# A change to a kernel

A Trainium2 kernel in raw Bass. Each change is traced through the code before it is run; then its result is given, and at the end why.

## The inputs

From the reference program:

~~~python
D_MODEL = 1024
BATCH = 1
SEQ = 4096
DEPTH = 1
CHUNK = 64
HEAD_DIM = 64
A_Q_HEADS = 8
A_KV_HEADS = 2
A_GROUP = A_Q_HEADS // A_KV_HEADS
A_WINDOW = 128
A_BACK_CHUNKS = A_WINDOW // CHUNK - 1
A_WIDTH = A_Q_HEADS * HEAD_DIM
A_KV_WIDTH = A_KV_HEADS * HEAD_DIM
B_HEADS = 8
B_BACK_CHUNKS = 8
B_MAX_REL = 128
B_WIDTH = B_HEADS * HEAD_DIM
N_BRANCHES = 2
ROT_DIM = HEAD_DIM // 4
ROPE_THETA = 500000.0
EPS = 1e-5
NEG_INF = -1e30
IN_SPLITS = [A_WIDTH, A_KV_WIDTH, A_KV_WIDTH, A_WIDTH,
             B_WIDTH, B_WIDTH, B_WIDTH, B_WIDTH,
             D_MODEL, D_MODEL]
IN_TOTAL = int(sum(IN_SPLITS))
kernel_name = "hybrid_swa_sink_chunked_relpos_block"
_drawn_inputs = setup_inputs
def setup_inputs(seed: int = 0) -> dict:
    key = jax.random.key(seed)
    ks = jax.random.split(key, 12)
    f32 = jnp.float32
    x = jax.random.normal(ks[0], (BATCH, SEQ, D_MODEL), f32)
    norm_g = 1.0 + 0.02 * jax.random.normal(ks[1], (DEPTH, D_MODEL), f32)
    w_in = jax.random.normal(ks[2], (DEPTH, D_MODEL, IN_TOTAL), f32) * D_MODEL ** -0.5
    a_sinks = 0.5 * jax.random.normal(ks[3], (DEPTH, A_Q_HEADS), f32)
    b_rel_bias = 0.1 * jax.random.normal(ks[4], (DEPTH, B_HEADS, 2 * B_MAX_REL + 1), f32)
    w_br_a = jax.random.normal(ks[5], (DEPTH, A_WIDTH, D_MODEL), f32) * A_WIDTH ** -0.5
    w_br_b = jax.random.normal(ks[6], (DEPTH, B_WIDTH, D_MODEL), f32) * B_WIDTH ** -0.5
    gate_bias = 0.02 * jax.random.normal(ks[7], (DEPTH, N_BRANCHES, D_MODEL), f32)
    w_out = jax.random.normal(ks[8], (DEPTH, D_MODEL, D_MODEL), f32) * D_MODEL ** -0.5
    final_g = 1.0 + 0.02 * jax.random.normal(ks[9], (D_MODEL,), f32)
    return {"x": x, "norm_g": norm_g, "w_in": w_in, "a_sinks": a_sinks,
            "b_rel_bias": b_rel_bias, "w_br_a": w_br_a, "w_br_b": w_br_b,
            "gate_bias": gate_bias, "w_out": w_out, "final_g": final_g}
def setup_inputs(seed=0):
    import zlib
    import numpy as np
    out = dict(_drawn_inputs(seed))
    spreads = {}
    factors = {'norm_g': 8.0, 'a_sinks': 8.0, 'b_rel_bias': 8.0, 'gate_bias': 8.0, 'final_g': 2.85}
    for name, (base, spread) in spreads.items():
        noise = np.random.default_rng([zlib.crc32(name.encode()), seed]).standard_normal(out[name].shape)
        drawn = base * np.exp(spread * noise) if base else spread * noise
        out[name] = __import__('jax').numpy.asarray(drawn.astype(out[name].dtype))
    for name, factor in factors.items():
        out[name] = (out[name] * factor).astype(out[name].dtype)
    return out
~~~

## The kernel

This version passes the check below. Parts that the changes do not touch are left out, as marked.

~~~python
import concourse.bass as bass
from concourse import mybir
import numpy as np
FP32 = mybir.dt.float32
FP32R = mybir.dt.float32r
BF16 = mybir.dt.bfloat16
ALU = mybir.AluOpType
ACT = mybir.ActivationFunctionType
AX = mybir.AxisListType
P = 128
D = 1024
KT = D // P
SEQ = 4096
BLK = 512
TT = BLK // P
NBLK = SEQ // BLK
HD = 64
PAIRS = 4
SETS = 2 * PAIRS
CHUNK = 64
A_KEYS = 2 * P
B_KEYS = 5 * P
B_HALF = B_KEYS // 2
BACK = B_KEYS // P - 1
NEG = -1e30
EPS = 1e-5
SCALE = HD ** -0.5
ORDER = [0, 4, 1, 5, 2, 6, 3, 7]
POS = {s: n for n, s in enumerate(ORDER)}
A_TURNS = [[(0, 0), (1, 0)], [(0, 1), (1, 1)], [(0, 2), (1, 2)], [(0, 3), (1, 3), (0, -1), (1, -1)]]
B_TURNS = [[(0, -1)], [(1, -1)], [(0, 0)], [(1, 0)], [(0, -2)], [(1, -2)], [(0, 1)], [(1, 1)],
           [(0, -3), (1, -3)], [(0, 2), (1, 2)], [(0, -4), (1, -4), (0, 3), (1, 3)]]
A_BURSTS = [[0], [1], [2], [3, -1]]
B_BURSTS = [[-1], [0], [-2], [1], [-3], [2], [-4, 3]]
A_OUT = (0, 1, 1, 0)
B_OUT = (0, 1, 0, 1, 0, 0, 1, 0, 0, 1, 0)
RING = 4
def turns_of(s):
    return A_TURNS if s < PAIRS else B_TURNS
def bursts_of(s):
    return A_BURSTS if s < PAIRS else B_BURSTS
# ... lines 42 to 65 left out
AHEAD = 3
HALVES = 2
O_TILES = KT // HALVES
V_BANK = 1
SQUARED_AT = (4, 5, 8, 10)
SPREAD_AT = 12
BROADCAST_AT = 17
NORMED_AT = 18
TILES = weight_tiles()
NW = len(TILES)
assert NW % 2 == 0 and len(set(TILES)) == NW
O_BANKED = 2
A_BEATS = "T0 F G T1 V0 F H D T2 V1 S0 F E0 T3 V2 F S1 V3 F E1 F F S2 F E2 F F S3 F E3 F"
B_BEATS = "F T0 F G T1 F H D T2 V0 F T3 F T4 V1 S0 F T5 E0 F T6 V2 S1 F T7 E1 F T8 V3 S2 F T9 E2 V4 S3 T10 F E3 V5 F V6"
BEATS_QUARTERS = 12
NORM_AFTER = 4
EARLY = 1
ROW_PARTS = 4
SPLIT_AT = (3, 1)
KEPT = range(PAIRS - 1, SETS)
QUARTERS = 4
def block_plan():
    plan = []
    def tile(name, n):
        i = TILES.index((name, n))
        return [[("mm", i, c)] for c in range(QUARTERS - 1)] + [[("mm", i, QUARTERS - 1), ("job", name, n)]]
    def tiles(first, last):
        return [g for t in TILES[TILES.index(first):TILES.index(last) + 1] for g in tile(*t)]
    q, v, k4 = tile("q", 0), tile("v", 0), tile("k", 4)
# ... lines 95 to 171 left out
        half, kk = divmod(e, O_TILES)
# ... lines 173 to 199 left out
PLAN = block_plan()
def check_plan():
    assert [step[1] for step in PLAN if step[:1] == ("mm",) and step[2] == 0] == list(range(NW))
USES_ACC = ("job", "turn_v", "rope_k", "rope", "norm")
check_plan()
def numbered(steps, kinds):
    return {step: n for n, step in enumerate(s for s in steps if s[0] in kinds)}
BRANCH = (("job", "ya"), ("job", "yb"))
JOB = numbered([s for s in PLAN if s[:2] not in BRANCH], USES_ACC)
NJOB = len(JOB)
def accumulators():
    where, used, tiles, open_ = {}, [0, 0], 0, False
    for step in PLAN:
        if step[0] == "mm" and TILES[step[1]][0] not in ("br", "o", "vt"):
            if step[2]:
                continue
            job_, bank_, open_ = ("job", *TILES[step[1]]), tiles % 2, True
            tiles += 1
        elif step[0] == "job" and step in JOB:
            open_ = False
            continue
        elif step[0] == "claim_o":
            job_, bank_ = step, step[1]
        elif step[0] == "claim_v":
            job_, bank_ = step, V_BANK
        elif step in JOB:
            job_, bank_ = step, (tiles - 1 - open_) % 2
        else:
            continue
        where[job_] = (bank_, used[bank_])
        used[bank_] += 1
    assert tiles % 2 == 0
    return where, used
WHERE, ON_BANK = accumulators()
ROPE_NO = numbered(PLAN, ("rope_k", "rope"))
NROPE = PAIRS + 1
KEEP_NO = numbered(PLAN, ("keep_k", "keep_v"))
NKEEP = len(KEEP_NO)
NUNIT = 2 * SETS * TT
NTILE = SETS * TT
def turn_table(first):
    no, on = {}, [0, 0]
    for step in PLAN:
        if step[0] == "turn_p" and segments(step[1], step[2], first):
            engine = (A_OUT if step[1] < PAIRS else B_OUT)[step[2]]
            on[engine] += 1
            no[step[1:]] = (len(no), engine, on[engine])
    assert len(no) % RING == 0
    return no, on
FIRST_TURN, FIRST_ON = turn_table(True)
TURN, TURN_ON = turn_table(False)
# ... lines 251 to 254 left out
def check_ring():
    for first, table in ((True, FIRST_TURN), (False, TURN)):
        done, at_ = {}, {}
        for i, step in enumerate(PLAN):
            if step[0] == "values":
                for turn in turns_for(step[1], step[2], first):
                    done[turn] = i
            elif step[0] == "turn_p":
                at_[step[1:]] = i
        order = list(table)
        for k, turn in enumerate(order):
            assert k < RING or done[order[k - RING]] < at_[turn], (first, turn)
check_ring()
def program(nc, x, x_t, w, near, far, sinks, norm_g, final_g, gate_b, rope_tab, perm, eye, out):
    off = [(nc.sbuf_base + 63) // 64 * 64]
    def at(name, shape, dt, offset):
        return nc.alloc_sbuf_tensor_at(name, shape, dt, offset=offset)
    def sb(name, shape, dt=FP32):
        size = int(np.prod(shape[1:])) * (2 if dt == BF16 else 4)
        here = off[0]
        off[0] += (size + 63) // 64 * 64
        return at(name, shape, dt, here)
    h_hi = sb("h_hi", [P, KT, BLK], FP32R)
    h_lo = sb("h_lo", [P, KT, BLK], FP32R)
    w_raw = [sb(f"w_raw{i}", [P, KT * P]) for i in range(2)]
    w_hi = [sb(f"w_hi{i}", [P, KT * P], FP32R) for i in range(2)]
    w_lo = [sb(f"w_lo{i}", [P, KT * P], FP32R) for i in range(2)]
    k_b = sb("k_b", [P, PAIRS, 2 * BLK])
    v_b = sb("v_b", [P, 2 * TT, PAIRS * P])
    k_a = sb("k_a", [P, P + BLK])
    v_a = sb("v_a", [P, 1 + TT, P])
    q_at = off[0]
    q = [sb(f"q{i}", [P, BLK]) for i in range(2)]
# ... lines 288 to 341 left out
    acc = [nc.alloc_psum_tensor(f"acc{i}", [P, BLK], FP32) for i in range(2)]
    sc = [nc.alloc_psum_tensor(f"sc{i}", [P, 2, BLK], FP32) for i in range(2)]
    ps_pt = nc.alloc_psum_tensor("ps_pt", [P, BLK], FP32)
    ps_o = nc.alloc_psum_tensor("ps_o", [P, BLK], FP32)
# ... lines 346 to 350 left out
    sem = nc.alloc_semaphore
# ... lines 352 to 355 left out
    w_in = [sem(f"w_in{i}") for i in range(2)]
    w_hi_done = sem("w_hi_done")
    w_split = sem("w_split")
    w_half_used = sem("w_half_used")
    acc_full = sem("acc_full")
    acc_free = [sem(f"acc_free{i}") for i in range(2)]
    y_full = sem("y_full")
# ... lines 363 to 395 left out
    m_hi_done = sem("m_hi_done")
    m_done = sem("m_done")
    kept = sem("kept")
    x_came = [sem(f"x_came{i}") for i in range(2)]
    x_ssq = sem("x_ssq")
    x_var = sem("x_var")
    x_rstd = sem("x_rstd")
# ... lines 403 to 411 left out
    zeroed = sem("zeroed")
    c_dve = sem("c_dve")
    N_CONSTS = 6
    ADDED = HALVES * TT - O_BANKED
    def x_tile(b, t):
        return rows[:, t, :] if isinstance(b, int) and b == 0 else x_in[t % 2][:, :]
    def xt_part(i):
        return slice(i * (KT // 2), (i + 1) * (KT // 2))
    def half_tile(half):
        return slice(half * (KT // 2) * P, (half + 1) * (KT // 2) * P)
    def split_at(step):
        half = SPLIT_AT.index(step[2])
        return step[1] + 2 - half, half
    def wait_full(eng, b, step):
        eng.wait_ge(acc_full, b * NJOB + (JOB[step] + 1))
    def wait_freed(eng, b, step):
        bank_, k = WHERE[step]
        eng.wait_ge(acc_free[bank_], b * ON_BANK[bank_] + (k + 1))
    def bank(step):
        return acc[WHERE[step][0]]
    def free(step):
        return acc_free[WHERE[step][0]]
    def tile_no(b, s, t):
        return b * NTILE + (POS[s] * TT + t)
# ... lines 436 to 443 left out
    def head_no(s, hh):
        return s + PAIRS * hh if s < PAIRS else 2 * (s - PAIRS) + hh
    def a_begin(first, t):
        return P if first and t == 0 else CHUNK
    def wait_tile_loaded(eng, b, n):
        eng.wait_ge(w_in[n % 2], 16 * (b * (NW // 2) + (n // 2 + 1)))
    def early_half(n):
        name, idx = TILES[n]
        return name != "br" and not (name == "o" and idx % O_TILES == O_TILES - 1)
    NEARLY = sum(early_half(n) for n in range(NW))
    def wait_tile_used(eng, b, n, half):
        if n < 0:
            b, n = b - 1, n + NW
        name, idx = TILES[n]
        if name == "br":
            eng.wait_ge(y_full, b * (2 * KT) + (2 * idx + half + 1))
        elif half == 0 and early_half(n):
            eng.wait_ge(w_half_used, b * NEARLY + (sum(early_half(i) for i in range(n)) + 1))
        elif name == "vt":
            eng.wait_ge(v_used, b * O_TILES + (idx + 1))
        elif name == "o":
            part_, kk = divmod(idx, O_TILES)
            if kk == O_TILES - 1:
                eng.wait_ge(o_full, b * (HALVES * TT) + TT * (part_ + 1))
            else:
                eng.wait_ge(o_used, b * (KT - HALVES) + (part_ * (O_TILES - 1) + kk + 1))
        else:
            wait_full(eng, b, ("job", name, idx))
# ... lines 472 to 479 left out
    def turn_wait(eng, b, turn):
        if isinstance(b, int) and b == 0:
            _, engine, n = FIRST_TURN[turn]
            eng.wait_ge(pt_out[engine], n)
        else:
            _, engine, n = TURN[turn]
            eng.wait_ge(pt_out[engine], b * TURN_ON[engine] + (n + FIRST_ON[engine] - TURN_ON[engine]))
    def ring(first, turn):
        return probs_t[(FIRST_TURN if first else TURN)[turn][0] % RING]
    def wait_kept(eng, b, kind, s):
        eng.wait_ge(kept, (b - 1) * NKEEP + (KEEP_NO[(kind, s)] + 1))
    def blocks(eng, body):
        body(0, True, False)
        with eng.Fori(1, NBLK - 1) as b:
            body(b, False, False)
        body(NBLK - 1, False, True)
    blk = nc.Block()
    with blk as block:
        @block.sync
        def _(sp):
            def load_w(b, n):
                if n >= NW:
                    b, n = b + 1, n - NW
                g = b * NW + n
                if not (isinstance(b, int) and g < 2):
                    sp.wait_ge(w_split, 2 * g - 2)
                sp.dma_start(w_raw[n % 2][:, :], w[n]).then_inc(w_in[n % 2], 16)
            def load_x(b, t):
                sp.dma_start(x_in[t % 2][:, :], x[bass.ds(b * BLK + t * P, P), :]).then_inc(x_came[t % 2], 16)
            def load_xt(b, i):
                sp.dma_start(xt[:, xt_part(i), :],
                             x_t[bass.ds(b, 1), :, xt_part(i), :].rearrange("a p k t -> (a p) k t")).then_inc(xt_in[i], 16)
            def load_rows(b, part_):
                c = slice(part_ * (D // ROW_PARTS), (part_ + 1) * (D // ROW_PARTS))
                sp.dma_start(rows[:, :, c],
                             x[bass.ds(b * BLK, BLK), c].rearrange("(t p) d -> p t d", p=P)).then_inc(rows_in[part_], 16)
            def store(b, t):
                sp.wait_ge(o_done, b * TT + (t + 1))
                sp.dma_start(out[bass.ds(b * BLK + t * P, P), :], rows[:, t, :]).then_inc(out_sent, 16)
            for t in range(TT):
                sp.dma_start(rows[:, t, :], x[t * P:(t + 1) * P, :]).then_inc(first_x_in[t], 16)
            sp.dma_start(g_in[:, :], norm_g).then_inc(norm_in, 16)
            sp.dma_start(ident[:, :], eye).then_inc(ident_in, 16)
            load_w(0, 0)
            for i in range(2):
                sp.dma_start(xt[:, xt_part(i), :], x_t[0][:, xt_part(i), :]).then_inc(xt_in[i], 16)
            load_w(0, 1)
            for dst, src in ((perm_raw[:, :], perm), (g_out[:, :], final_g), (bias[:, 0:8, :], near), (far_sb[:, :], far),
                             (sink_sb[:, :], sinks), (gb_raw[:, :], gate_b)):
                sp.dma_start(dst, src).then_inc(consts_in, 16)
            sp.dma_start(cs[:, :, :], rope_tab[0]).then_inc(cs_in, 16)
            def body(b, first, last):
                for step in PLAN:
                    if step[0] == "mm" and step[2] == 0 and not (last and step[1] + 2 >= NW):
                        load_w(b, step[1] + 2)
                    elif step == ("scores", ORDER[-1], 0) and not last:
                        sp.wait_ge(rope_done, (b + 1) * NROPE)
                        sp.dma_start(cs[:, :, :], rope_tab[bass.ds(b + 1, 1)].rearrange("a p c t -> (a p) c t")).then_inc(cs_in, 16)
                    elif step[0] == "fetch_x" and not last:
                        t = step[1]
                        if t == 0:
                            sp.wait_ge(y_full, b * (2 * KT) + 2 * KT)
                        elif t >= 2:
                            sp.wait_ge(x_ssq, (b + 1) * TT + (t - 1))
                        load_x(b + 1, t)
                    elif step[0] == "fetch_xt" and not last:
                        load_xt(b + 1, step[1])
                    elif step[0] == "fetch_rows":
                        if step[1] == 0:
                            sp.wait_ge(y_full, b * (2 * KT) + 2 * KT)
                        load_rows(b, step[1])
                    elif step[0] == "store" and not first:
                        store(b - 1, step[1])
            blocks(sp, body)
            for t in range(TT):
                store(NBLK - 1, t)
            sp.wait_ge(out_sent, 16 * TT * NBLK)
        @block.gpsimd
        def _(pool):
            def hold(semaphore, count):
                pool.wait_ge(semaphore, count)
                pool.sem_inc(pool_waited, 1)
            pool.memset(mhalf[:, :], -0.5).then_inc(zeroed, 1)
            pool.memset(k_a[:, 0:P], 0.0).then_inc(zeroed, 1)
            pool.memset(v_a[:, 0, :], 0.0).then_inc(zeroed, 1)
            pool.memset(k_b[:, :, 0:BLK], 0.0).then_inc(zeroed, 1)
            pool.memset(v_b[:, 0:TT, :], 0.0).then_inc(zeroed, 1)
            pool.wait_ge(zeroed, 5)
            def rsqrt(which, t, n, got, got_count, mid, done, count):
                hold(got, got_count)
                pool.tensor_scalar(var[:, which, t:t + n], ssq[:, which, t:t + n], 1.0 / D, EPS,
                                   ALU.mult, ALU.add).then_inc(mid, 1)
                hold(mid, count)
                pool.tensor_tensor(rstd[:, which, t:t + n], var[:, which, t:t + n], mhalf[:, 0:n],
                                   ALU.pow).then_inc(done, 1)
            def rsqrt_x(b):
                rsqrt(0, 0, TT, x_ssq, (b + 1) * TT, x_var, x_rstd, b + 1)
            def rsqrt_row(b, t):
                rsqrt(1, t, 1, o_ssq, b * TT + (t + 1), o_var, o_rstd, b * TT + (t + 1))
            def split_lo(b, n, half):
                if n >= NW:
                    b, n = b + 1, n - NW
                c = half_tile(half)
                pool.wait_ge(w_hi_done, b * (2 * NW) + (2 * n + half + 1))
                pool.tensor_tensor(w_lo[n % 2][:, c], w_raw[n % 2][:, c], w_hi[n % 2][:, c].bitcast(FP32),
                                   ALU.subtract).then_inc(w_split, 1)
            rsqrt_x(0)
            for half in range(3):
                split_lo(0, half // 2, half % 2)
            def body(b, first, last):
                for step in PLAN:
                    if step[0] == "mm" and step[2] in SPLIT_AT:
                        n, half = split_at(step)
                        if not (last and n >= NW):
                            split_lo(b, n, half)
                    elif step[0] == "keep_k" and not last:
                        s = step[1]
                        hold(scores_full, tile_no(b, s, TT - 1) + 1)
                        if s < PAIRS:
                            pool.tensor_copy(k_a[:, 0:P], k_a[:, BLK:BLK + P]).then_inc(kept, 1)
                        else:
                            pool.tensor_copy(k_b[:, s - PAIRS, 0:BLK], k_b[:, s - PAIRS, BLK:2 * BLK]).then_inc(kept, 1)
                    elif step[0] == "keep_v" and not last:
                        s = step[1]
                        hold(pair_valued, b * SETS + (POS[s] + 1))
                        if s < PAIRS:
                            pool.tensor_copy(v_a[:, 0, :], v_a[:, TT, :]).then_inc(kept, 1)
                        else:
                            c = (s - PAIRS) * P
                            pool.tensor_copy(v_b[:, 0:TT, c:c + P], v_b[:, TT:2 * TT, c:c + P]).then_inc(kept, 1)
                    elif step[0] == "next_rstd" and not last:
                        rsqrt_x(b + 1)
                    elif step[0] == "finish" and not first:
                        rsqrt_row(b - 1, step[1])
            blocks(pool, body)
            for t in range(TT):
                rsqrt_row(NBLK - 1, t)
        @block.tensor
        def _(pe):
            pe.wait_ge(ident_in, 16)
            def claim(b, step):
                bank_, k = WHERE[step]
                if not (isinstance(b, int) and b == 0 and k == 0):
                    pe.wait_ge(acc_free[bank_], b * ON_BANK[bank_] + k)
# ... lines 624 to 632 left out
            def turn_rstd(b):
                pe.wait_ge(x_spread, b + 1)
                if not (isinstance(b, int) and b == 0):
                    pe.wait_ge(rows_added, (b - 1) * ADDED + 1)
                for t in range(TT):
                    mm = pe.transpose(ps_rstd[:, t * P:(t + 1) * P], spread[:, t, :], ident[:, :])
                mm.then_inc(rstd_turned, 1)
            turn_rstd(0)
            pe.wait_ge(zeroed, 5)
            def token_products(b, n, c):
                half, kk = divmod(TILES[n][1], O_TILES)
                closing = kk == O_TILES - 1
                if c % 2 == 0:
                    pe.wait_ge(w_split, b * (2 * NW) + (2 * n + (2 if closing else c // 2 + 1)))
                    if half == 0:
                        pe.wait_ge(m_done, b * KT + (KT if closing else 2 * kk + c // 2 + 1))
                if half and kk == 0 and c == 0:
                    pe.wait_ge(ya_read, b * KT + KT)
                    pe.wait_ge(yb_read, b * KT + KT)
                if closing:
                    todo = [(c, j) for j in range(2)]
                else:
                    todo = [(2 * (c % 2) + i, c // 2) for i in range(2)]
                for t, j in todo:
                    k = 2 * kk + j
                    dst = ps_tok[half][t]
                    m_h, m_l = m_hi[:, k, t * P:(t + 1) * P], m_lo[:, k, t * P:(t + 1) * P]
                    hi = w_hi[n % 2][:, j * BLK:(j + 1) * BLK]
                    lo = w_lo[n % 2][:, j * BLK:(j + 1) * BLK]
                    pe.matmul(dst, m_h, hi, start=k == 0, stop=False)
                    pe.matmul(dst, m_h, lo, start=False, stop=False)
                    mm = pe.matmul(dst, m_l, hi, start=False, stop=k == KT - 1)
                if closing:
                    mm.then_inc(o_full, 1)
                elif c == 1:
                    mm.then_inc(w_half_used, 1)
                elif c == QUARTERS - 1:
                    mm.then_inc(o_used, 1)
            def value_columns(b, first, n, c):
                kk = TILES[n][1]
                if c % 2 == 0:
                    pe.wait_ge(w_split, b * (2 * NW) + (2 * n + c // 2 + 1))
                    pe.wait_ge(h_done, b * KT + (2 * kk + c // 2 + 1))
                if n == 0 and c == 0 and not first:
                    pe.wait_ge(rows_added, (b - 1) * ADDED + TT)
                j = c // 2
                k = 2 * kk + j
                for t in (2 * (c % 2), 2 * (c % 2) + 1):
                    dst = ps_v[t]
                    h_h, h_l = h_hi[:, k, t * P:(t + 1) * P], h_lo[:, k, t * P:(t + 1) * P]
                    hi = w_hi[n % 2][:, j * BLK:(j + 1) * BLK]
                    lo = w_lo[n % 2][:, j * BLK:(j + 1) * BLK]
                    pe.matmul(dst, h_h, hi, start=k == 0, stop=False)
                    pe.matmul(dst, h_h, lo, start=False, stop=False)
                    mm = pe.matmul(dst, h_l, hi, start=False, stop=k == KT - 1)
                if c == 1:
                    mm.then_inc(w_half_used, 1)
                elif c == QUARTERS - 1:
                    mm.then_inc(v_used, 1)
            def products(b, first, n, c):
# ... lines 693 to 702 left out
                elif c == 0 and not branch:
                    claim(b, ("job", name, idx))
                if c % 2 == 0:
                    pe.wait_ge(w_split, b * (2 * NW) + (2 * n + c // 2 + 1))
                if branch and idx == 0 and c % 2 == 0:
                    pe.wait_ge(y_done, b * SETS + (POS[PAIRS - 1] + 1, SETS)[c // 2])
                src_hi, src_lo = (y_hi, y_lo) if branch else (h_hi, h_lo)
                dst = ps_y[c // 2] if branch else bank(("job", name, idx))
                for k in (2 * c, 2 * c + 1):
                    hi = w_hi[n % 2][:, k * P:(k + 1) * P]
                    lo = w_lo[n % 2][:, k * P:(k + 1) * P]
                    begin = k == 0 or branch and k == 4
                    end = k == KT - 1 or branch and k == 3
                    pe.matmul(dst[:, :], hi, src_hi[:, k, :], start=begin, stop=False)
# ... lines 717 to 813 left out
            def body(b, first, last):
                for step in PLAN:
                    kind = step[0]
                    if kind == "mm":
                        products(b, first, step[1], step[2])
                    elif kind in ("rope", "rope_k"):
                        claim(b, step)
                        pe.wait_ge(rope_lo, b * NROPE + (ROPE_NO[step] + 1))
                        pe.matmul(bank(step)[:, :], perm_r[:, :], pre_hi[:, :], start=True, stop=False)
                        pe.matmul(bank(step)[:, :], perm_r[:, :], pre_lo[:, :], start=False,
                                  stop=True).then_inc(acc_full, 1)
                    elif kind == "scores":
                        scores(b, first, step[1], step[2])
                    elif kind == "turn_p":
                        turn_p(b, first, step[1], step[2])
                    elif kind == "values":
                        values(b, first, step[1], step[2])
                    elif kind == "turn_v":
                        claim_with(b, step, ("job", "v", step[1]))
                        turn_four(b, step, turned)
                    elif kind == "norm":
                        claim(b, step)
                        pe.wait_ge(rows_ready, b * SETS + (POS[step[1]] + 1))
                        turn_four(b, step, part)
                    elif kind in ("claim_o", "claim_v"):
                        claim(b, step)
                    elif kind == "next_spread" and not last:
                        turn_rstd(b + 1)
            blocks(pe, body)
        @block.scalar
        def _(act):
            def split_hi(b, n, half):
                if n >= NW:
                    b, n = b + 1, n - NW
                c = half_tile(half)
                wait_tile_loaded(act, b, n)
                if not (isinstance(b, int) and b == 0 and n < 2):
                    wait_tile_used(act, b, n - 2, half)
                act.activation(w_hi[n % 2][:, c], w_raw[n % 2][:, c], ACT.Copy).then_inc(w_hi_done, 1)
            def square_x(b, t):
                if isinstance(b, int) and b == 0:
                    act.wait_ge(first_x_in[t], 16)
                else:
                    act.wait_ge(x_came[t % 2], 16 * ((b - 1) * (TT // 2) + (t // 2 + 1)))
                if t:
                    act.wait_ge(x_ssq, b * TT + t)
                act.activation(junk[:, :], x_tile(b, t), ACT.Square,
                               accum_out=ssq[:, 0, t:t + 1]).then_inc(x_ssq, 1)
# ... lines 862 to 868 left out
            def h_part(b, k):
                act.wait_ge(x_normed, b * KT + (k + 1))
                act.activation(h_hi[:, k, :], xt[:, k, :], ACT.Copy).then_inc(h_hi_done, 1)
            for t in range(TT):
                square_x(0, t)
            for half in range(2):
                split_hi(0, 0, half)
            for k in range(KT):
                h_part(0, k)
            split_hi(0, 1, 0)
            def job_done(b, first, step):
                name, idx = step[1:]
                ps = bank(step)[:, :]
                wait_full(act, b, step)
                if name in ("k", "q") and idx < PAIRS:
                    no = ROPE_NO[("rope_k" if name == "k" else "rope", idx)]
                    if not (first and no == 0):
                        act.wait_ge(rope_done, b * NROPE + no)
                    act.activation(pre[:, :], ps, ACT.Copy,
                                   scale=SCALE if name == "q" else 1.0).then_inc(free(step), 1)
                    wait_freed(act, b, step)
                    act.activation(pre_hi[:, :], pre[:, :], ACT.Copy).then_inc(rope_hi, 1)
                elif name == "k":
                    if not first:
                        wait_kept(act, b, "keep_k", idx)
                    act.activation(k_b[:, idx - PAIRS, BLK:2 * BLK], ps, ACT.Copy).then_inc(free(step), 1)
                elif name == "q":
                    act.activation(q[POS[idx] % 2][:, :], ps, ACT.Copy, scale=SCALE).then_inc(free(step), 1)
                elif name == "v":
                    act.activation(turned[:, :], ps, ACT.Copy).then_inc(free(step), 1)
                elif name == "z":
                    act.activation(th[:, 0, :], ps, ACT.Tanh, scale=0.5).then_inc(z_tanh, 1)
                elif name in ("ga", "gb"):
                    i = ("ga", "gb").index(name)
                    if name == "ga" and idx == 0:
                        wait_freed(act, b, ("job", "z", ORDER[-1]))
                    act.activation(th[:, 2 * (idx % AHEAD) + i, :], ps, ACT.Tanh, scale=0.5,
                                   bias=gb_half[:, i * KT + idx:i * KT + idx + 1]).then_inc(free(step), 1)
            def body(b, first, last):
                for step in PLAN:
                    kind = step[0]
                    if kind == "mm" and step[2] in SPLIT_AT:
                        n, half = split_at(step)
                        if not (last and n >= NW):
                            split_hi(b, n, half)
                    elif kind == "v_out":
                        act.wait_ge(v_used, (b + 1) * O_TILES)
                        if not first:
                            wait_kept(act, b, "keep_v", SETS - 1)
                        for t in (0, 2):
                            act.activation(v_b[:, TT + t, :], ps_v[t], ACT.Copy).then_inc(v_out[0], 1)
                    elif kind == "merge_hi":
                        d = step[1]
                        act.wait_ge(m_whole, b * KT + (d + 1))
                        act.activation(m_hi[:, d, :], whole[:, :], ACT.Copy, scale=0.5).then_inc(m_hi_done, 1)
                    elif kind == "job" and step[1] not in ("ya", "yb"):
                        job_done(b, first, step)
                    elif kind == "exps":
                        s, t = step[1:]
                        for hh in range(2):
                            c = 2 * t + hh
                            act.wait_ge(neg_ready, unit(b, s, t, hh) + 1)
                            p_ = weights_of(s, hh, t)
                            if s >= PAIRS:
                                p_ = p_.rearrange("p (c k) -> p c k", c=2)
                            act.activation(p_, score_tile(s, hh, t), ACT.Exp, bias=negm[:, POS[s] % 2, c:c + 1],
                                           accum_out=sums[:, POS[s] % 2, c:c + 1]).then_inc(probs_ready, 1)
                    elif kind == "turn_p":
                        turn, parts = step[1:], segments(*step[1:], first)
                        if parts and TURN[turn][1] == 0:
                            n = sum(part_[3] for part_ in parts) * P
                            act.wait_ge(pt_full, turned_by(b, turn))
                            act.activation(ring(first, turn)[:, 0:n], ps_pt[:, 0:n], ACT.Copy).then_inc(pt_out[0], 1)
                    elif kind == "sink" and step[1] < PAIRS:
                        s = step[1]
                        nm = negm[:, POS[s] % 2, :].rearrange("p (t h) -> p h t", h=2)
                        es = esink[:, :].rearrange("p (t h) -> p h t", h=2)
                        for hh in range(2):
                            head = head_no(s, hh)
                            act.activation(es[:, hh, :], nm[:, hh, :], ACT.Exp,
                                           bias=sink_sb[:, head:head + 1]).then_inc(sink_exp, 1)
                    elif kind == "gate":
                        s = step[1]
                        act.wait_ge(y_whole, b * SETS + (POS[s] + 1))
                        if s == ORDER[0] and not first:
                            act.wait_ge(out_sent, b * (16 * TT))
                        act.activation(y_hi[:, s, :], whole[:, :], ACT.Copy).then_inc(y_hi_done, 1)
                    elif kind == "next_square" and not last:
                        square_x(b + 1, step[1])
                    elif kind == "next_h" and not last:
                        h_part(b + 1, step[1])
                    elif kind == "square" and not first:
                        square_row(b - 1, step[1])
# ... lines 962 to 1040 left out
            def job_done(b, first, step):
                name, idx = step[1:]
                if name == "z":
                    n = POS[idx]
                    dve.wait_ge(z_tanh, b * SETS + (n + 1))
                    if n >= 2:
                        wait_freed(dve, b, ("norm", ORDER[n - 2]))
                    elif n == 1 and not first:
                        dve.wait_ge(o_ssq, b * TT)
                    dve.scalar_tensor_tensor(out=z[n % 2][:, :], in0=th[:, 0, :], scalar=1.0,
                                             in1=bank(step)[:, :],
                                             op0=ALU.add, op1=ALU.mult).then_inc(free(step), 1)
                elif name in ("ya", "yb"):
                    i = ("ya", "yb").index(name)
                    wait_freed(dve, b, ("job", ("ga", "gb")[i], idx))
                    dve.wait_ge(y_full, b * (2 * KT) + (2 * idx + i + 1))
                    dst = (part, gate)[i]
                    dve.scalar_tensor_tensor(out=dst[:, :], in0=th[:, 2 * (idx % AHEAD) + i, :], scalar=1.0,
                                             in1=ps_y[i],
                                             op0=ALU.add, op1=ALU.mult).then_inc((ya_read, yb_read)[i], 1)
                    if i:
                        dve.wait_ge(ya_read, b * KT + (idx + 1))
                        dve.wait_ge(yb_read, b * KT + (idx + 1))
                        dve.tensor_tensor(whole[:, :], part[:, :], gate[:, :], ALU.add).then_inc(m_whole, 1)
# ... lines 1065 to 1167 left out
    half = rot // 2
# ... lines 1169 to 1172 left out
    perm = np.zeros((P, P), np.float32)
# ... lines 1174 to 1182 left out
def kernel(x, norm_g, w_in, a_sinks, b_rel_bias, w_br_a, w_br_b, gate_bias, w_out, final_g):
    import concourse.bacc as bacc
    from concourse.bass_utils import run_bass_kernel_spmd
    x, norm_g, w_in, a_sinks, b_rel_bias, w_br_a, w_br_b, gate_bias, w_out, final_g = (
        np.asarray(a) for a in (x, norm_g, w_in, a_sinks, b_rel_bias, w_br_a, w_br_b, gate_bias, w_out, final_g))
# ... lines 1188 to 1217 left out
    near = np.ascontiguousarray(b_rel_bias[0][:, np.clip(dist, -P, P) + P].transpose(1, 0, 2))
    far = np.ascontiguousarray(np.broadcast_to(b_rel_bias[0][:, 2 * P], (P, 8)))
    rope_tab, perm = rope_tables()
# ... lines 1221 to 1229 left out
    nc = bacc.Bacc("TRN2", target_bir_lowering=False, num_devices=1)
    args = {n: nc.dram_tensor(n, a.shape, mybir.dt.from_np(a.dtype), kind="ExternalInput").ap()
            for n, a in arrays.items()}
    args["out"] = nc.dram_tensor("out", (SEQ, D), FP32, kind="ExternalOutput").ap()
    program(nc, **args)
    r = run_bass_kernel_spmd(nc, [arrays], core_ids=[0])
    return r.results[0]["out"].reshape(1, SEQ, D)
~~~

## The check

Each version is built for the chip and then run in the instruction-level simulator with its race detector on. The run must end, and the outputs must be finite and agree with the reference within bounds. A version can fail by a data race, a semaphore race, a deadlock, NaN or inf, wrong values, a read of memory that it has not written, or a refusal by the build. The simulator fills memory that was never written with NaN and refuses most reads of bytes that still belong to an earlier tile.

## Change 1, to the kernel above

~~~diff
--- before.py
+++ after.py
@@ -82,6 +82,7 @@
 EARLY = 1
 ROW_PARTS = 4
 SPLIT_AT = (3, 1)
+LOAD_AT = (2, 0)
 KEPT = range(PAIRS - 1, SETS)
 QUARTERS = 4
 def block_plan():
@@ -233,8 +234,9 @@
 WHERE, ON_BANK = accumulators()
 ROPE_NO = numbered(PLAN, ("rope_k", "rope"))
 NROPE = PAIRS + 1
-KEEP_NO = numbered(PLAN, ("keep_k", "keep_v"))
+KEEP_NO = numbered([s for s in PLAN if s[0] == "keep_k" or s == ("keep_v", PAIRS - 1)], ("keep_k", "keep_v"))
 NKEEP = len(KEEP_NO)
+VALUES_NO = numbered([s for s in PLAN if s[0] == "keep_v" and s[1] >= PAIRS], ("keep_v",))
 NUNIT = 2 * SETS * TT
 NTILE = SETS * TT
 def turn_table(first):
@@ -265,7 +267,7 @@
         for k, turn in enumerate(order):
             assert k < RING or done[order[k - RING]] < at_[turn], (first, turn)
 check_ring()
-def program(nc, x, x_t, w, near, far, sinks, norm_g, final_g, gate_b, rope_tab, perm, eye, out):
+def program(nc, x, x_t, w, w_kept, near, far, sinks, norm_g, final_g, gate_b, rope_tab, perm, eye, out):
     off = [(nc.sbuf_base + 63) // 64 * 64]
     def at(name, shape, dt, offset):
         return nc.alloc_sbuf_tensor_at(name, shape, dt, offset=offset)
@@ -276,11 +278,11 @@
         return at(name, shape, dt, here)
     h_hi = sb("h_hi", [P, KT, BLK], FP32R)
     h_lo = sb("h_lo", [P, KT, BLK], FP32R)
-    w_raw = [sb(f"w_raw{i}", [P, KT * P]) for i in range(2)]
-    w_hi = [sb(f"w_hi{i}", [P, KT * P], FP32R) for i in range(2)]
-    w_lo = [sb(f"w_lo{i}", [P, KT * P], FP32R) for i in range(2)]
+    w_tile = [sb(f"w_tile{i}", [P, 2, 2, BLK], FP32R) for i in range(2)]
     k_b = sb("k_b", [P, PAIRS, 2 * BLK])
+    v_b_at = off[0]
     v_b = sb("v_b", [P, 2 * TT, PAIRS * P])
+    w_raw = [at(f"w_raw{i}", [P, KT * P], FP32, v_b_at + 4 * KT * P * i) for i in range(2)]
     k_a = sb("k_a", [P, P + BLK])
     v_a = sb("v_a", [P, 1 + TT, P])
     q_at = off[0]
@@ -356,6 +358,8 @@
     w_in = [sem(f"w_in{i}") for i in range(2)]
     w_hi_done = sem("w_hi_done")
     w_split = sem("w_split")
+    w_stored = [sem(f"w_stored{i}") for i in range(4)]
+    w_here = [sem(f"w_here{i}") for i in range(4)]
     w_half_used = sem("w_half_used")
     acc_full = sem("acc_full")
     acc_free = [sem(f"acc_free{i}") for i in range(2)]
@@ -396,6 +400,7 @@
     m_hi_done = sem("m_hi_done")
     m_done = sem("m_done")
     kept = sem("kept")
+    values_kept = sem("values_kept")
     x_came = [sem(f"x_came{i}") for i in range(2)]
     x_ssq = sem("x_ssq")
     x_var = sem("x_var")
@@ -418,7 +423,21 @@
     def xt_part(i):
         return slice(i * (KT // 2), (i + 1) * (KT // 2))
     def half_tile(half):
-        return slice(half * (KT // 2) * P, (half + 1) * (KT // 2) * P)
+        return slice(half * BLK, (half + 1) * BLK)
+    def w_hi(n, half):
+        return w_tile[n % 2][:, half, 0, :]
+    def w_lo(n, half):
+        return w_tile[n % 2][:, half, 1, :]
+    def w_slot(n, half):
+        return n % 2 * 2 + half
+    def w_row(n, k):
+        c = slice(k % TT * P, (k % TT + 1) * P)
+        return w_hi(n, k // TT)[:, c], w_lo(n, k // TT)[:, c]
+    def wait_weights(eng, b, n, half):
+        if isinstance(b, int) and b == 0:
+            eng.wait_ge(w_split, 2 * n + half + 1)
+        else:
+            eng.wait_ge(w_here[w_slot(n, half)], b * (8 * NW) + (16 * (n // 2 + 1) - 8 * NW))
     def split_at(step):
         half = SPLIT_AT.index(step[2])
         return step[1] + 2 - half, half
@@ -445,8 +464,6 @@
         return s + PAIRS * hh if s < PAIRS else 2 * (s - PAIRS) + hh
     def a_begin(first, t):
         return P if first and t == 0 else CHUNK
-    def wait_tile_loaded(eng, b, n):
-        eng.wait_ge(w_in[n % 2], 16 * (b * (NW // 2) + (n // 2 + 1)))
     def early_half(n):
         name, idx = TILES[n]
         return name != "br" and not (name == "o" and idx % O_TILES == O_TILES - 1)
@@ -487,7 +504,10 @@
     def ring(first, turn):
         return probs_t[(FIRST_TURN if first else TURN)[turn][0] % RING]
     def wait_kept(eng, b, kind, s):
-        eng.wait_ge(kept, (b - 1) * NKEEP + (KEEP_NO[(kind, s)] + 1))
+        if kind == "keep_v" and s >= PAIRS:
+            eng.wait_ge(values_kept, (b - 1) * PAIRS + (VALUES_NO[(kind, s)] + 1))
+        else:
+            eng.wait_ge(kept, (b - 1) * NKEEP + (KEEP_NO[(kind, s)] + 1))
     def blocks(eng, body):
         body(0, True, False)
         with eng.Fori(1, NBLK - 1) as b:
@@ -497,13 +517,23 @@
     with blk as block:
         @block.sync
         def _(sp):
-            def load_w(b, n):
+            def load_raw(n):
+                if n >= 2:
+                    sp.wait_ge(w_split, 2 * n - 2)
+                sp.dma_start(w_raw[n % 2][:, :], w[n]).then_inc(w_in[n % 2], 16)
+            def store_split(n):
+                for half in range(2):
+                    sp.wait_ge(w_split, 2 * n + half + 1)
+                    sp.dma_start(w_kept[n, :, half, :, :],
+                                 w_tile[n % 2][:, half, :, :].bitcast(FP32)).then_inc(w_stored[w_slot(n, half)], 16)
+            def load_split(b, n, half):
+                wait_tile_used(sp, b, n - 2, half)
                 if n >= NW:
-                    b, n = b + 1, n - NW
-                g = b * NW + n
-                if not (isinstance(b, int) and g < 2):
-                    sp.wait_ge(w_split, 2 * g - 2)
-                sp.dma_start(w_raw[n % 2][:, :], w[n]).then_inc(w_in[n % 2], 16)
+                    if isinstance(b, int) and b == 0:
+                        sp.wait_ge(w_stored[w_slot(n, half)], 16 * (NW // 2))
+                    n -= NW
+                sp.dma_start(w_tile[n % 2][:, half, :, :].bitcast(FP32),
+                             w_kept[n, :, half, :, :]).then_inc(w_here[w_slot(n, half)], 16)
             def load_x(b, t):
                 sp.dma_start(x_in[t % 2][:, :], x[bass.ds(b * BLK + t * P, P), :]).then_inc(x_came[t % 2], 16)
             def load_xt(b, i):
@@ -520,18 +550,24 @@
                 sp.dma_start(rows[:, t, :], x[t * P:(t + 1) * P, :]).then_inc(first_x_in[t], 16)
             sp.dma_start(g_in[:, :], norm_g).then_inc(norm_in, 16)
             sp.dma_start(ident[:, :], eye).then_inc(ident_in, 16)
-            load_w(0, 0)
+            load_raw(0)
             for i in range(2):
                 sp.dma_start(xt[:, xt_part(i), :], x_t[0][:, xt_part(i), :]).then_inc(xt_in[i], 16)
-            load_w(0, 1)
+            load_raw(1)
             for dst, src in ((perm_raw[:, :], perm), (g_out[:, :], final_g), (bias[:, 0:8, :], near), (far_sb[:, :], far),
                              (sink_sb[:, :], sinks), (gb_raw[:, :], gate_b)):
                 sp.dma_start(dst, src).then_inc(consts_in, 16)
             sp.dma_start(cs[:, :, :], rope_tab[0]).then_inc(cs_in, 16)
             def body(b, first, last):
                 for step in PLAN:
-                    if step[0] == "mm" and step[2] == 0 and not (last and step[1] + 2 >= NW):
-                        load_w(b, step[1] + 2)
+                    if step[0] == "mm" and step[2] == 0 and first:
+                        store_split(step[1])
+                        if step[1] + 2 < NW:
+                            load_raw(step[1] + 2)
+                    if step[0] == "mm" and step[2] in LOAD_AT:
+                        n = step[1] + (2 if step[2] else 1)
+                        if n >= NW and not last or n < NW and not first:
+                            load_split(b, n, 0 if step[2] else 1)
                     elif step == ("scores", ORDER[-1], 0) and not last:
                         sp.wait_ge(rope_done, (b + 1) * NROPE)
                         sp.dma_start(cs[:, :, :], rope_tab[bass.ds(b + 1, 1)].rearrange("a p c t -> (a p) c t")).then_inc(cs_in, 16)
@@ -550,6 +586,9 @@
                         load_rows(b, step[1])
                     elif step[0] == "store" and not first:
                         store(b - 1, step[1])
+                if first:
+                    for slot in range(4):
+                        sp.wait_ge(w_stored[slot], 16 * (NW // 2))
             blocks(sp, body)
             for t in range(TT):
                 store(NBLK - 1, t)
@@ -563,8 +602,7 @@
             pool.memset(k_a[:, 0:P], 0.0).then_inc(zeroed, 1)
             pool.memset(v_a[:, 0, :], 0.0).then_inc(zeroed, 1)
             pool.memset(k_b[:, :, 0:BLK], 0.0).then_inc(zeroed, 1)
-            pool.memset(v_b[:, 0:TT, :], 0.0).then_inc(zeroed, 1)
-            pool.wait_ge(zeroed, 5)
+            pool.wait_ge(zeroed, 4)
             def rsqrt(which, t, n, got, got_count, mid, done, count):
                 hold(got, got_count)
                 pool.tensor_scalar(var[:, which, t:t + n], ssq[:, which, t:t + n], 1.0 / D, EPS,
@@ -576,22 +614,22 @@
                 rsqrt(0, 0, TT, x_ssq, (b + 1) * TT, x_var, x_rstd, b + 1)
             def rsqrt_row(b, t):
                 rsqrt(1, t, 1, o_ssq, b * TT + (t + 1), o_var, o_rstd, b * TT + (t + 1))
-            def split_lo(b, n, half):
-                if n >= NW:
-                    b, n = b + 1, n - NW
-                c = half_tile(half)
-                pool.wait_ge(w_hi_done, b * (2 * NW) + (2 * n + half + 1))
-                pool.tensor_tensor(w_lo[n % 2][:, c], w_raw[n % 2][:, c], w_hi[n % 2][:, c].bitcast(FP32),
+            def split_lo(n, half):
+                pool.wait_ge(w_hi_done, 2 * n + half + 1)
+                pool.tensor_tensor(w_lo(n, half), w_raw[n % 2][:, half_tile(half)], w_hi(n, half).bitcast(FP32),
                                    ALU.subtract).then_inc(w_split, 1)
+            def keep_values(s):
+                c = (s - PAIRS) * P
+                pool.tensor_copy(v_b[:, 0:TT, c:c + P], v_b[:, TT:2 * TT, c:c + P]).then_inc(values_kept, 1)
             rsqrt_x(0)
             for half in range(3):
-                split_lo(0, half // 2, half % 2)
+                split_lo(half // 2, half % 2)
             def body(b, first, last):
                 for step in PLAN:
-                    if step[0] == "mm" and step[2] in SPLIT_AT:
+                    if step[0] == "mm" and step[2] in SPLIT_AT and first:
                         n, half = split_at(step)
-                        if not (last and n >= NW):
-                            split_lo(b, n, half)
+                        if n < NW:
+                            split_lo(n, half)
                     elif step[0] == "keep_k" and not last:
                         s = step[1]
                         hold(scores_full, tile_no(b, s, TT - 1) + 1)
@@ -604,13 +642,17 @@
                         hold(pair_valued, b * SETS + (POS[s] + 1))
                         if s < PAIRS:
                             pool.tensor_copy(v_a[:, 0, :], v_a[:, TT, :]).then_inc(kept, 1)
-                        else:
-                            c = (s - PAIRS) * P
-                            pool.tensor_copy(v_b[:, 0:TT, c:c + P], v_b[:, TT:2 * TT, c:c + P]).then_inc(kept, 1)
+                        elif not first:
+                            keep_values(s)
                     elif step[0] == "next_rstd" and not last:
                         rsqrt_x(b + 1)
                     elif step[0] == "finish" and not first:
                         rsqrt_row(b - 1, step[1])
+                if first:
+                    pool.wait_ge(w_split, 2 * NW)
+                    for s in ORDER:
+                        if s >= PAIRS:
+                            keep_values(s)
             blocks(pool, body)
             for t in range(TT):
                 rsqrt_row(NBLK - 1, t)
@@ -638,12 +680,13 @@
                     mm = pe.transpose(ps_rstd[:, t * P:(t + 1) * P], spread[:, t, :], ident[:, :])
                 mm.then_inc(rstd_turned, 1)
             turn_rstd(0)
-            pe.wait_ge(zeroed, 5)
+            pe.wait_ge(zeroed, 4)
             def token_products(b, n, c):
                 half, kk = divmod(TILES[n][1], O_TILES)
                 closing = kk == O_TILES - 1
                 if c % 2 == 0:
-                    pe.wait_ge(w_split, b * (2 * NW) + (2 * n + (2 if closing else c // 2 + 1)))
+                    for j in range(2) if closing and c == 0 else () if closing else (c // 2,):
+                        wait_weights(pe, b, n, j)
                     if half == 0:
                         pe.wait_ge(m_done, b * KT + (KT if closing else 2 * kk + c // 2 + 1))
                 if half and kk == 0 and c == 0:
@@ -657,8 +700,7 @@
                     k = 2 * kk + j
                     dst = ps_tok[half][t]
                     m_h, m_l = m_hi[:, k, t * P:(t + 1) * P], m_lo[:, k, t * P:(t + 1) * P]
-                    hi = w_hi[n % 2][:, j * BLK:(j + 1) * BLK]
-                    lo = w_lo[n % 2][:, j * BLK:(j + 1) * BLK]
+                    hi, lo = w_hi(n, j), w_lo(n, j)
                     pe.matmul(dst, m_h, hi, start=k == 0, stop=False)
                     pe.matmul(dst, m_h, lo, start=False, stop=False)
                     mm = pe.matmul(dst, m_l, hi, start=False, stop=k == KT - 1)
@@ -671,7 +713,7 @@
             def value_columns(b, first, n, c):
                 kk = TILES[n][1]
                 if c % 2 == 0:
-                    pe.wait_ge(w_split, b * (2 * NW) + (2 * n + c // 2 + 1))
+                    wait_weights(pe, b, n, c // 2)
                     pe.wait_ge(h_done, b * KT + (2 * kk + c // 2 + 1))
                 if n == 0 and c == 0 and not first:
                     pe.wait_ge(rows_added, (b - 1) * ADDED + TT)
@@ -680,8 +722,7 @@
                 for t in (2 * (c % 2), 2 * (c % 2) + 1):
                     dst = ps_v[t]
                     h_h, h_l = h_hi[:, k, t * P:(t + 1) * P], h_lo[:, k, t * P:(t + 1) * P]
-                    hi = w_hi[n % 2][:, j * BLK:(j + 1) * BLK]
-                    lo = w_lo[n % 2][:, j * BLK:(j + 1) * BLK]
+                    hi, lo = w_hi(n, j), w_lo(n, j)
                     pe.matmul(dst, h_h, hi, start=k == 0, stop=False)
                     pe.matmul(dst, h_h, lo, start=False, stop=False)
                     mm = pe.matmul(dst, h_l, hi, start=False, stop=k == KT - 1)
@@ -703,14 +744,13 @@
                 elif c == 0 and not branch:
                     claim(b, ("job", name, idx))
                 if c % 2 == 0:
-                    pe.wait_ge(w_split, b * (2 * NW) + (2 * n + c // 2 + 1))
+                    wait_weights(pe, b, n, c // 2)
                 if branch and idx == 0 and c % 2 == 0:
                     pe.wait_ge(y_done, b * SETS + (POS[PAIRS - 1] + 1, SETS)[c // 2])
                 src_hi, src_lo = (y_hi, y_lo) if branch else (h_hi, h_lo)
                 dst = ps_y[c // 2] if branch else bank(("job", name, idx))
                 for k in (2 * c, 2 * c + 1):
-                    hi = w_hi[n % 2][:, k * P:(k + 1) * P]
-                    lo = w_lo[n % 2][:, k * P:(k + 1) * P]
+                    hi, lo = w_row(n, k)
                     begin = k == 0 or branch and k == 4
                     end = k == KT - 1 or branch and k == 3
                     pe.matmul(dst[:, :], hi, src_hi[:, k, :], start=begin, stop=False)
@@ -842,14 +882,12 @@
             blocks(pe, body)
         @block.scalar
         def _(act):
-            def split_hi(b, n, half):
-                if n >= NW:
-                    b, n = b + 1, n - NW
-                c = half_tile(half)
-                wait_tile_loaded(act, b, n)
-                if not (isinstance(b, int) and b == 0 and n < 2):
-                    wait_tile_used(act, b, n - 2, half)
-                act.activation(w_hi[n % 2][:, c], w_raw[n % 2][:, c], ACT.Copy).then_inc(w_hi_done, 1)
+            def split_hi(n, half):
+                act.wait_ge(w_in[n % 2], 16 * (n // 2 + 1))
+                if n >= 2:
+                    wait_tile_used(act, 0, n - 2, half)
+                    act.wait_ge(w_stored[w_slot(n, half)], 16 * (n // 2))
+                act.activation(w_hi(n, half), w_raw[n % 2][:, half_tile(half)], ACT.Copy).then_inc(w_hi_done, 1)
             def square_x(b, t):
                 if isinstance(b, int) and b == 0:
                     act.wait_ge(first_x_in[t], 16)
@@ -872,10 +910,10 @@
             for t in range(TT):
                 square_x(0, t)
             for half in range(2):
-                split_hi(0, 0, half)
+                split_hi(0, half)
             for k in range(KT):
                 h_part(0, k)
-            split_hi(0, 1, 0)
+            split_hi(1, 0)
             def job_done(b, first, step):
                 name, idx = step[1:]
                 ps = bank(step)[:, :]
@@ -907,10 +945,10 @@
             def body(b, first, last):
                 for step in PLAN:
                     kind = step[0]
-                    if kind == "mm" and step[2] in SPLIT_AT:
+                    if kind == "mm" and step[2] in SPLIT_AT and first:
                         n, half = split_at(step)
-                        if not (last and n >= NW):
-                            split_hi(b, n, half)
+                        if n < NW:
+                            split_hi(n, half)
                     elif kind == "v_out":
                         act.wait_ge(v_used, (b + 1) * O_TILES)
                         if not first:
@@ -1230,6 +1268,7 @@
     nc = bacc.Bacc("TRN2", target_bir_lowering=False, num_devices=1)
     args = {n: nc.dram_tensor(n, a.shape, mybir.dt.from_np(a.dtype), kind="ExternalInput").ap()
             for n, a in arrays.items()}
+    args["w_kept"] = nc.dram_tensor("w_kept", (NW, P, 2, 2, BLK), FP32, kind="Internal").ap()
     args["out"] = nc.dram_tensor("out", (SEQ, D), FP32, kind="ExternalOutput").ap()
     program(nc, **args)
     r = run_bass_kernel_spmd(nc, [arrays], core_ids=[0])
~~~

### Trace

1. The diff in order.
 - `LOAD_AT = (2, 0)` is new.
 - `KEEP_NO` drops `keep_v` for pairs 4-7; `VALUES_NO` numbers those.
 - Weights: `w_tile[2]` `[P,2,2,BLK]` replaces `w_hi`/`w_lo`; `w_raw` moves onto `v_b`.
 - New semaphores: `w_stored[4]`, `w_here[4]`, `values_kept`.
 - Helpers `w_slot`, `w_row`, `wait_weights`; `wait_kept` gets two branches.
 - Sync: `load_raw`, `store_split`, `load_split`, and a closing wait after block 0.
 - Pool: no `v_b` memset, `zeroed` is 4, splits only in block 0, late `keep_values`.
 - Tensor: `wait_weights` and new operands. Scalar: `split_hi` only in block 0. DRAM `w_kept` is Internal.

2. Space. `w_hi` and `w_lo` took 4 × 4096 = 16384 bytes per partition; `w_tile` takes 2 × 8192 = 16384. `w_raw` no longer takes 8192 of its own, so the total falls. `v_b` is 8·512·4 = 16384 bytes. `w_raw[0]` covers bytes 0-4095 and `w_raw[1]` 4096-8191, which is exactly `v_b[:, 0:TT, :]`.

3. Does anything else touch `v_b[:, 0:TT]` in block 0? `v_out` writes `TT + t`, the other half. Back tiles of B are in `B_TURNS` with negative indices, and `turn_table(True)` drops turns for which `segments(..., first)` is empty, so some are filtered. `segments` and `values` are left out, so the filter inside a mixed turn such as `(0, -4), ..., (0, 3)` is not visible. The old memset cannot show whether a read existed. This stays a small open point.

4. Handover of the region. Pool after block 0 does `pool.wait_ge(w_split, 2 * NW)`. Each `w_split` increment is on a subtract that waited `w_hi_done`, which waited `w_in`. So raw loads, ScalarE reads and Pool reads are all complete. The `hold(pair_valued, ...)` in the `keep_v` step still runs in block 0, since only the copy moved under `elif not first`. The second half was therefore written and used before it is copied. These copies stay in a partition.

5. Counts of `values_kept`. In block 0 four increments come in `ORDER` filtered: 4, 5, 6, 7. `v_out` in block 1 waits `(1 - 1) * 4 + (VALUES_NO[keep_v, 7] + 1)`; four pairs exist in `KEPT`, so with 7 last this is 4. At block 7 it is 28, after seven blocks of copies. `kept` now has five `keep_k` and one `keep_v` (pair 3), so `NKEEP` is 6, and Pool increments exactly those in plan order. VectorE's wait for its half of `v_out` is left out; any call through `wait_kept` with `keep_v` and `s >= PAIRS` gets the new semaphore.

6. Raw loads in block 0. `load_raw(n)` waits `w_split >= 2n-2`: for n=2 that is 2, both halves of tile 0. Pool splits (0,0),(0,1),(1,0), then at mm(0,1) (1,1), at mm(0,3) (2,0). The last, (NW-1,1), falls at mm(NW-2,1). Each tile is split once, so `w_split` ends at 2·NW.

7. Rewriting `w_tile` in block 0. `split_hi(n, half)` waits `wait_tile_used(n-2)` and `w_stored >= 16*(n//2)`: n=2 and n=3 both need 16, one store on that slot. Pool writes lo only after `w_hi_done`, so it inherits both waits. Can two stores on one `w_stored` overlap? The store of n+2 waits for its split, which waits for the full 16 of n. That matches the Trainium skill's DMA page: one semaphore per in-flight slot, and only the full increment means landed.

8. Deadlock in block 0? SP at mm(n,0) waits split (n,1), done by the others at mm(n-1,1), which needs raw tile n issued at mm(n-2,0) and the store of n-2 issued there too. Each of these dependences points backwards in the plan.

9. First reloads. mm(NW-2,2) gives n=NW half 0; mm(NW-1,0) gives NW half 1; mm(NW-1,2) gives NW+1 half 0. Each waits `w_stored[slot] >= 16*(NW//2)`. NW is even, so that is every store on that slot, including the one reading the bytes now overwritten and the one that wrote `w_kept[0]` or `w_kept[1]`. NW+1 half 1 is loaded in block 1 at mm(0,0), after the end-of-block wait on all four slots. Later tiles are covered by the same wait, so no DRAM read precedes its write.

10. Counts of `w_here`. Each slot has NW/2 loads a block, 8·NW increments. Block 1, n=0 waits 8NW+16-8NW = 16. Block 1, n=NW-1 waits 8NW. Block 2, n=0 waits 8NW+16, and block 7 starts at 48NW+16. In the last block `n >= NW` is skipped. A reload of a slot waits `wait_tile_used`, signalled after PE met the previous `w_here`, so increments of two loads cannot mix.

11. Does the SP wait come too early? At mm(i,2) half 0 of tile i is awaited. For early tiles `w_half_used` rises at c==1. The exception is a closing `o` tile: `wait_ge(o_full, ...)` needs mm(i,3), which lies after SP's position. PE has waited both halves at c==0 and needs no new weight at c=2 or 3. A hang would need a PE step in that one gap that depends on an SP transfer in the same gap. `block_plan` is partly left out. `SPREAD_AT = 12` and `SQUARED_AT` ending at 10 suggest the fetches precede the spread well, so no cycle shows.

12. Ordering lost by removing `split_hi` in later blocks. `merge_hi` waits `m_whole`, reached through `y_full` of this block, after PE's earlier products. `y_hi` is rewritten after `y_whole`, also through PE. `th`, `q` and `turned` follow `wait_full` or `wait_freed`. Pool's remaining work has its own `hold` waits. Nothing printed leaned on the removed waits alone.

13. Operands. `w_hi(n, j)` is 512 contiguous columns, `w_row` 128, with k=0..3 in half 0 and k=4..7 in half 1, as before. The DMA bitcasts the float32r side to FP32 and `w_kept` is FP32, so there is no cast; the Trainium skill's DMA page says that a float32r destination always casts and needs GpSimd. Bytes are already rounded by the copy and the subtract. Would the build object that float32r matmul operands are now also written by an FP32 DMA? The Trainium skill does not say, and `perm_raw` staged towards `perm_r` leaves a doubt.

14. Weighing. No printed line yields a fault. The riskiest new access is the reload of `w_tile` from `w_kept` at the end of block 0, closed by `sp.wait_ge(w_stored[w_slot(n, half)], 16 * (NW // 2))` with `wait_tile_used`. Open points are the float32r producer rule, the unseen block-0 reads of `v_b`, and the early `o_full` wait. The forecast is a pass.

Verdict before the run: it passes the check (chance of passing: 77 in 100).

### Result

The version passed the check. It also gave the right result on a Trainium2 chip.

## Why change 1 passed

A near version deadlocked:

~~~text
DeadlockException: Deadlock detected!
simulate(): machine quiescent with 5 timeline(s) still parked — deadlock:
  Core 0: SP waits for PE, PE waits for SP.
  The program has branches, so an instruction said to be still to come may never run.
  Core 0: SP is stuck at I-523 (DMACopy, kernel.py:537): v_used (Sem132) is 5 and must be >= 6. PE I-3972 (Matmult, kernel.py:727) adds 1 on each pass of its loop, and PE is stuck in that loop at I-3991; 7 more instructions would add to it.
[cut]
~~~

From that version to this one:

~~~diff
--- before.py
+++ after.py
@@ -528,11 +528,9 @@
                                  w_tile[n % 2][:, half, :, :].bitcast(FP32)).then_inc(w_stored[w_slot(n, half)], 16)
             def load_split(b, n, half):
+                wait_tile_used(sp, b, n - 2, half)
                 if n >= NW:
-                    wait_tile_used(sp, b, n - 2, half)
                     if isinstance(b, int) and b == 0:
                         sp.wait_ge(w_stored[w_slot(n, half)], 16 * (NW // 2))
                     n -= NW
-                else:
-                    wait_tile_used(sp, b, n - 2, half)
                 sp.dma_start(w_tile[n % 2][:, half, :, :].bitcast(FP32),
                              w_kept[n, :, half, :, :]).then_inc(w_here[w_slot(n, half)], 16)
@@ -569,5 +567,5 @@
                     if step[0] == "mm" and step[2] in LOAD_AT:
                         n = step[1] + (2 if step[2] else 1)
-                        if n >= NW and not last or n >= 2 and not first:
+                        if n >= NW and not last or n < NW and not first:
                             load_split(b, n, 0 if step[2] else 1)
                     elif step == ("scores", ORDER[-1], 0) and not last:
@@ -589,4 +587,7 @@
                     elif step[0] == "store" and not first:
                         store(b - 1, step[1])
+                if first:
+                    for slot in range(4):
+                        sp.wait_ge(w_stored[slot], 16 * (NW // 2))
             blocks(sp, body)
             for t in range(TT):
~~~

The easiest place to break is the seam between blocks, at tile 1 half 1. Half 1 of a tile is loaded at c == 0 of the tile before, so the plan of block b - 1 cannot load it for tile 1: that would need step ("mm", NW, 0). It must be loaded at mm(0,0) of block b, where n is 1. The line `n < NW and not first` admits it.

The near version had `n >= 2 and not first`, so that load was never issued. PE then waits on `w_here[3]` for tile 1 at c == 2. SP, at mm(2,0), wants tile 3 half 1 and waits for tile 1 to be used. That wait is 4 + 2 = 6 in block 1, and `v_used` is 5: four from block 0 and one from tile 0. The message states this cycle, SP for PE and PE for SP; that PE's parked wait is `w_here[3]` is likely, as the message does not name it.

The added load is the first touch of slot 3 after block 0. The loads at the end of block 0 already wait for the stores on slots 0 to 2; the closing `sp.wait_ge(w_stored[slot], 16 * (NW // 2))` covers slot 3. What happens without it was not run. The deciding rule comes from the code: each `wait_weights` needs one matching load per slot.

The trace in hindsight. The forecast was right. Steps 9 and 10 decided it: step 9 places tile 1 half 1 at mm(0,0) of block 1 and covers its stores with the closing wait, and step 10 gives a first wait of 16 and 8·NW increments a block. Recounted, (NW // 2) loads of 16 per slot agree, as do 28 and 48·NW + 16.

One phrase in step 5 is wrong: `KEPT` is `range(PAIRS - 1, SETS)` and holds five sets, 3 to 7. Four of them are at or above `PAIRS`, so the counts 4 and 28 stand.

Step 3 rested on the left-out `segments` and `values`, step 11 on the left-out plan, and step 12 partly on left-out bodies. The result settles the three open points: no read in block 0 of `v_b[:, 0:TT]`, which then holds raw weights, spoils the result, the early `o_full` wait closes no cycle, and the build accepts these float32r operands, which an FP32 DMA from the Internal `w_kept` wrote.

To carry over. When a per-tile preload is issued from the steps of earlier tiles and wraps across a loop's blocks, list for each slot which step loads tiles 0 and 1 of the next block, and match the number of loads per block to the wait formula. Check also that the first reload of each slot waits for the last store that reads it.
